# A change to a kernel

A Trainium2 kernel in raw Bass for eight cores. Each change is traced through the code before it is run; then its result is given, and at the end why.

## The inputs

From the reference program:

~~~python
D_MODEL = 2048
BATCH = 4
SEQ = 2048
DEPTH = 1
HEAD_DIM = 128
N_Q_HEADS = 8
N_KV_HEADS = 2
Q_PER_KV = N_Q_HEADS // N_KV_HEADS
ATTN_WIDTH = N_Q_HEADS * HEAD_DIM
KV_WIDTH = N_KV_HEADS * HEAD_DIM
FOURIER_GROUPS = 8
FOURIER_GROUP_DIM = 128
FOURIER_WIDTH = FOURIER_GROUPS * FOURIER_GROUP_DIM
MIX_WIDTH = ATTN_WIDTH + FOURIER_WIDTH
IN_WIDTH = ATTN_WIDTH + 2 * KV_WIDTH + FOURIER_WIDTH
Q_BLOCK = 128
GRID_W = 64
ROPE_THETA = 10000.0
ROPE_PAIRS = HEAD_DIM // 4
D_FF = 5632
CONV_WIDTH = 3
EPS = 1e-6
kernel_name = "hybrid_attn_fourier_convffn_encoder"
def setup_inputs(seed: int = 0) -> dict:
    key = jax.random.key(seed)
    ks = jax.random.split(key, 16)
    f32 = jnp.float32
    def nrm(k, shape, fan_in):
        return jax.random.normal(k, shape, f32) * (fan_in ** -0.5)
    def gain(k, shape):
        return 1.0 + 0.02 * jax.random.normal(k, shape, f32)
    return {
        "x": jax.random.normal(ks[0], (BATCH, SEQ, D_MODEL), f32),
        "norm1_g": gain(ks[1], (DEPTH, D_MODEL)),
        "w_in": nrm(ks[2], (DEPTH, D_MODEL, IN_WIDTH), D_MODEL),
        "q_norm_g": gain(ks[3], (DEPTH, HEAD_DIM)),
        "k_norm_g": gain(ks[4], (DEPTH, HEAD_DIM)),
        "w_fmix": nrm(ks[5], (DEPTH, FOURIER_GROUPS, FOURIER_GROUP_DIM, FOURIER_GROUP_DIM), FOURIER_GROUP_DIM),
        "attn_out_g": gain(ks[6], (DEPTH, ATTN_WIDTH)),
        "fourier_out_g": gain(ks[7], (DEPTH, FOURIER_WIDTH)),
        "w_out": nrm(ks[8], (DEPTH, MIX_WIDTH, D_MODEL), MIX_WIDTH),
        "norm2_g": gain(ks[9], (DEPTH, D_MODEL)),
        "w_up": nrm(ks[10], (DEPTH, D_MODEL, 2 * D_FF), D_MODEL),
        "conv_w": nrm(ks[11], (DEPTH, CONV_WIDTH, 2 * D_FF), CONV_WIDTH),
        "conv_b": 0.01 * jax.random.normal(ks[12], (DEPTH, 2 * D_FF), f32),
        "w_down": nrm(ks[13], (DEPTH, D_FF, D_MODEL), D_FF),
        "final_g": gain(ks[14], (D_MODEL,)),
    }
~~~

## The kernel

This version passes the check below. Parts that the changes do not touch are left out, as marked.

~~~python
import collections
from contextlib import ExitStack
import numpy as np
import ml_dtypes
import concourse.bass as bass
import concourse.mybir as mybir
from concourse.bass_utils import run_bass_kernel_spmd
F32 = mybir.dt.float32
BF16 = mybir.dt.bfloat16
F8 = mybir.dt.float8e4
AF = mybir.ActivationFunctionType
ALU = mybir.AluOpType
AX = mybir.AxisListType
D = 2048
S = 2048
T = 1024
NOWN = T + 2
NF = 257
UT = T + 4
HD = 128
NH = 8
# ... lines 22 to 28 stand in the diff
NST = 4
WK_AT = [0, 1, 2, 4, 6, 8, 10, 12, 14, 16]
WV_AT = [0, 2, 4, 8, 12, 16]
POSTS = [("k", t, 0) for t in range(8)] + [("q", t, 0) for t in range(9)]
for _t in range(8):
    POSTS += [("q", _t, 1), ("k", 8 + _t, 0)]
POSTS.append(("q", 8, 1))
ROPE_ROWS = [t if kind == "k" else (t if t < 8 else 16) for kind, t, _ in POSTS]
RING = [("post", p) for p in range(4, 17)] + [("f", t) for t in range(8)]
RING += [("post", p) for p in range(17, 34)] + [("fold", i) for i in range(16)]
RING_OF = {what: n for n, what in enumerate(RING)}
# ... lines 40 to 66 left out
    at = {p: [] for p in range(NPAIR + LAG)}
# ... lines 68 to 100 left out
FILL_AT, LATER_AT, FILL_USERS, FILL_USER = _fill_plan()
# ... lines 102 to 107 left out
FILL_FREED = []
# ... lines 109 to 122 left out
def fill_freed_dve(what):
    who, value = FILL_FREED[FILL_USER[what]]
# ... lines 125 to 132 left out
PW = [(0, 342), (342, 342), (684, 342)]
W0_TILES = [(4, (2,)), (5, (3,)), (6, (2,)), (0, (2, 3)), (1, (0,)), (2, (1,)), (3, (2,)), (7, (4, 5))]
W0_ADDS = {4: (1,), 5: (2,), 6: (3,), 0: (4, 5), 1: (6,), 2: (7,), 3: (8,), 7: (9, 10)}
N_W0 = 10
W_UNITS = [(dc, wi) for cbk, wi in ((1, 0), (1, 1), (1, 2), (2, 0), (3, 0), (2, 1), (3, 1), (2, 2), (3, 2))
# ... lines 138 to 140 left out
def _wout_plan():
    sums, squares, parts = [], [], []
    waiting, todo = [], []
    for m, (dc, wi) in enumerate(W_UNITS):
        now = []
        if len(waiting) > (1 if dc > 12 else 0):
            now.append(waiting.pop(0))
# ... lines 148 to 152 left out
        else:
            squares.append([])
            waiting.append((dc, wi))
        parts.append(todo[:3])
        del todo[:3]
    assert waiting == [(14, 2), (15, 2)] and not todo
    return sums, squares, parts
W_SUMS, W_SQUARES, W_PARTS = _wout_plan()
SQF_ORDER = [u for us in W_SQUARES for u in us]
SQF_AT = {u: i for i, u in enumerate(SQF_ORDER)}
SQF_RING = {}
for _u in SQF_ORDER:
    if _u[0]:
        SQF_RING[_u] = len(SQF_RING)
U2_VALUE = {(0, k): k + 1 for k in range(16)}
# ... lines 168 to 197 stand in the diff
    if col0 == 512:
        return [(0, 1, 0, 1), (1, 127, 511, -1)]
    return [(0, 128, 1024 - col0, -1)]
def z_first(t):
    return (128 * (t - 4), 1) if t >= 4 else (1 + 128 * (3 - t), 2)
class Mark:
    def __init__(self, sem):
        self.sem = sem
        self.n = 0
    def up(self):
        self.n += 1
        return self.n
def build_program():
    nc = bass.Bass("TRN2", target_bir_lowering=False)
    def dram(name, shape, dt=F32, kind="ExternalInput"):
        return nc.dram_tensor(name, list(shape), dt, kind=kind).ap()
# ... lines 214 to 234 left out
    wup_d = dram("wup", [128, 22 * 8192])
    wdn_d = dram("wdn", [128, 44 * 2048])
# ... lines 237 to 240 left out
    with es:
        arena = es.enter_context(nc.sbuf_tensor("arena", [128, ARENA_BYTES // 4], F32))
        psum = es.enter_context(nc.psum_tensor("psum", [128, 4096], F32))
        def sem(name):
            return es.enter_context(nc.semaphore(name))
        def at(off, nbytes, dtype=F32, shape=None, **dims):
            ap = arena[:, off // 4:(off + nbytes + 3) // 4]
            if dtype != F32:
                ap = ap.bitcast(dtype)
            return ap.rearrange(shape, **dims) if shape else ap
        def ps(bank, n=512, off=0):
            return psum[:, bank * 512 + off:bank * 512 + off + n]
# ... lines 253 to 256 left out
        R_SLOT, R_F, R_Q, R_MIX, R_A, R_C = 0, 49152, 81920, 114944, 147840, 207744
        slots = [at(R_SLOT + i * 16384, 16384, BF16) for i in range(3)]
        slots_kc = [s_.rearrange("p (k c) -> p k c", c=512) for s_ in slots]
        ident = at(R_C, 256, BF16)
        cw = at(R_C + 256, 1056)
        cb = at(R_C + 1312, 352)
# ... lines 263 to 314 left out
        wx = at(R_A, 16384, BF16)
        wx_kc = wx.rearrange("p (k c) -> p k c", c=512)
        hT = at(R_F, 16 * 4104, F32, "p (k t) -> p k t", t=1026)
        fcp = at(R_F + 6 * 4104, 4096)
        sqj = at(R_F + 6 * 4104 + 4096, 2048, BF16)
        acc = at(R_A + 44800, 4104)
        rT = at(R_A + 48904, 4104)
        sqf = [at(R_A + 53008 + i * 1376, 1376) for i in range(2)]
        sqb3 = [at(R_A + 55760 + i * 688, 688, BF16) for i in range(3)]
# ... lines 324 to 334 stand in the diff
        accd = at(R_A + 21504, 2048)
        accdb = at(R_A + 23552, 1024, BF16)
        rd = [at(R_A + 24576 + i * 2048, 2048) for i in range(3)]
        def post_src(p):
            kind, t, _ = POSTS[p]
# ... lines 340 to 345 left out
        def post_col(p):
            kind, t, _ = POSTS[p]
# ... lines 348 to 350 left out
        d_g1, d_gk, d_gq, d_id, d_small = (sem(n_) for n_ in ("d_g1", "d_gk", "d_gq", "d_id", "d_small"))
        d_stg = [sem(f"d_stg{i}") for i in range(4)]
        d_wk = [sem(f"d_wk{i}") for i in range(9)]
        d_wv = [sem(f"d_wv{i}") for i in range(5)]
        d_rope = [sem(f"d_rope{i}") for i in range(4)]
        d_win0, d_win1, d_win3, d_win4 = (sem(f"d_win{i}") for i in (0, 1, 3, 4))
# ... lines 357 to 372 stand in the diff
        s_zD, s_on, s_sqr, s_ssum, s_atm = (sem(n_) for n_ in ("s_zD", "s_on", "s_sqr", "s_ssum", "s_atm"))
        s_ems, s_fn, s_sqh, s_hss, s_hf = (sem(n_) for n_ in ("s_ems", "s_fn", "s_sqh", "s_hss", "s_hf"))
# ... lines 375 to 381 stand in the diff
            w3 = slots_kc[0]
            w2 = slots_kc[1]
            for k in range(16):
                e.wait_ge(s_xcv, k + 1)
                if k in WK_AT:
                    e.wait_ge(d_wk[WK_AT.index(k)], 16)
# ... lines 388 to 395 left out
                e.matmul(ps(7, 1, 8)[0:66, :], xsq[k % 4][:, T:T + 66], onec, start=False, stop=k == 15,
                         skip_group_check=True).then_inc(s_xst, 1)
# ... lines 398 to 403 left out
            for k in range(16):
                if k in WV_AT:
                    e.wait_ge(d_wv[WV_AT.index(k)], 16)
# ... lines 407 to 410 left out
            def ring_tile(n):
# ... lines 412 to 416 left out
                else:
                    before, j = RING[n - 5]
# ... lines 419 to 448 left out
            def tail(j):
                _, rows, heads = post_src(j)
# ... lines 451 to 667 left out
            def first_block(t):
                banks = dict(W0_TILES)[t]
                edge = t in (0, 7)
                c0, n = (1 + t * 128 if t else 0), (129 if edge else 128)
# ... lines 672 to 723 left out
            def norm_sum(dc, wi):
                c0, n = PW[wi]
                b = 6 + wi % 2
                q = 4 * wi + dc - 12
                if dc == 12:
                    e.wait_ge(s_accb, wi + 1)
                    e.matmul(ps(b, n), ones, accb[:, c0:c0 + n], start=True, stop=False)
                e.wait_ge(s_sqb, q + 1)
                e.matmul(ps(b, n), ones, sqb3[q % 3][:, 0:n], start=False, stop=dc == 15).then_inc(s_smm, 1)
            for m_, (dc, wi) in enumerate(W_UNITS):
                c0, n = PW[wi]
                if (dc, wi) == (4, 0):
                    e.wait_ge(d_wx, 16)
                elif (dc, wi) == (8, 0):
                    e.wait_ge(d_wo2, 16)
                elif (dc, wi) == (12, 0):
                    e.wait_ge(d_wo3, 16)
                e.wait_ge(s_wh, (6, 7, 8, 5)[m_] if m_ < 4 else N_W0 + m_ - 3)
                w = wx_kc if dc < 8 else slots_kc[0 if dc < 12 else 1]
                for fc in range(16):
                    m = e.matmul(ps(m_ % 4, n), w[:, fc, (dc % 4) * 128:(dc % 4 + 1) * 128], mixT[:, fc, c0:c0 + n],
                                 start=fc == 0, stop=fc == 15)
# ... lines 746 to 833 stand in the diff
            def last_sum(wv, j):
                if wv == 1:
                    e.wait_ge(s_fb, j + 1)
                    e.matmul(ps(5, 320), ones, sqb[j % 4][:, 0:320], start=j == 0, stop=j == 15).then_inc(s_fm, 1)
# ... lines 838 to 842 left out
            for dc in range(16):
                e.wait_ge(s_fh, 16 + dc - 5)
                last_mms(ps(FIN_RING[(16 + dc) % 6], 320), dc, 512, 320, 0, nch).then_inc(s_fd, 1)
# ... lines 846 to 865 left out
        def _(e):
# ... lines 867 to 896 left out
            def post(p):
                kind, t, _ = POSTS[p]
# ... lines 899 to 962 left out
            def out_norm(i):
# ... lines 964 to 966 left out
                e.activation(junkq, pout, AF.Square, accum_out=stat[:, c:c + 1], saturate=False,
                             scale=RT_1024).then_inc(s_astep, 1)
# ... lines 969 to 1002 left out
            def norm_root(wi):
                c0, n = PW[wi]
                e.wait_ge(s_smm, 4 * wi + 4)
                e.activation(rT[:, c0:c0 + n], ps(6 + wi % 2, n), AF.Ln, bias=epsc, scale=1.0 / D).then_inc(s_astep, 1)
                e.wait_ge(s_astep, step.up())
                e.activation(rT[:, c0:c0 + n], rT[:, c0:c0 + n], AF.Exp, scale=-0.5).then_inc(s_rT, 1)
            e.wait_ge(s_wh, N_W0)
            for m_, (dc, wi) in enumerate(W_UNITS):
# ... lines 1011 to 1013 left out
                for d_, w_ in W_SQUARES[m_]:
                    c0, n = PW[w_]
                    hv = hT[:, d_, c0:c0 + n]
                    if d_ == 0:
                        e.activation(acc[:, c0:c0 + n], hv, AF.Square)
                        continue
                    if d_ > 3:
                        e.wait_ge(s_wh, W_ADD[(d_, w_)])
# ... lines 1022 to 1024 left out
                    e.activation(sqf[i % 2][:, 0:n], hv, AF.Square).then_inc(s_sqf, 1)
                if dc >= 12:
                    c0, n = PW[wi]
                    q = 4 * wi + dc - 12
                    e.wait_ge(s_wh, W_ADD[(dc, wi)])
                    if q >= 3:
# ... lines 1031 to 1051 stand in the diff
                e.activation(rd[wv][:, 0:n], ps(bank, n), AF.Ln, bias=epsc, scale=1.0 / D).then_inc(s_astep, 1)
                e.wait_ge(s_astep, step.up())
                e.activation(rd[wv][:, 0:n], rd[wv][:, 0:n], AF.Exp, scale=-0.5).then_inc(s_rd, 1)
            for dc in range(16):
# ... lines 1056 to 1058 left out
                e.activation(accd if dc == 0 else sqd[dc % 3], hT[:, dc, 1:513], AF.Square).then_inc(s_fq, 1)
            for dc in range(16):
# ... lines 1061 to 1066 left out
                e.activation(sqb[dc % 4][:, 0:320], hT[:, dc, 513:833], AF.Square).then_inc(s_fb, 1)
# ... lines 1068 to 1081 left out
        def _(e):
# ... lines 1083 to 1109 left out
            def post(p):
                bank, rows, heads = post_src(p)
                n = heads * 128
                _, r = post_ss(p)
# ... lines 1114 to 1268 left out
            def first_add(t):
                banks = dict(W0_TILES)[t]
                edge = t in (0, 7)
                c0, n = (1 + t * 128 if t else 0), (129 if edge else 128)
                for i, value in enumerate(W0_ADDS[t]):
                    a, b = (2 * i, 2 * i + 2) if edge else (0, 4)
                    hv = hT[:, a:b, c0:c0 + n]
# ... lines 1276 to 1312 left out
            def norm_part(wi, k):
                c0, n = PW[wi]
                dst, src, r_ = u2T[:, k, c0:c0 + n], hT[:, k, c0:c0 + n], rT[:, c0:c0 + n]
                if wi == 1:
                    dst = u2T[:, k, c0:c0 + 346].rearrange("p (s c) -> p s c", c=173)[:, :, 0:171]
                    src, r_ = src.rearrange("p (s c) -> p s c", c=171), r_.rearrange("p (s c) -> p s c", c=171)
                elif wi == 2:
                    dst = u2T[:, k, c0 + 2:c0 + 2 + n]
# ... lines 1321 to 1325 left out
                if (wi, k) == (1, 15):
                    e.wait_ge(s_u2, U2_VALUE[(1, 15)])
                    for to, at_ in ((513, 515), (514, 512)):
                        e.tensor_scalar(u2T[:, :, to:to + 1], u2T[:, :, at_:at_ + 1], hm[:, 1:2], None,
                                        ALU.mult).then_inc(s_u2, 1)
            e.wait_ge(d_small, 80)
            for m_, (dc, wi) in enumerate(W_UNITS):
                c0, n = PW[wi]
                hv = hT[:, dc, c0:c0 + n]
                if dc == 12:
                    e.wait_ge(s_acc, SQF_RING[(11, wi)] + 1)
                    e.tensor_copy(accb[:, c0:c0 + n], acc[:, c0:c0 + n]).then_inc(s_accb, 1)
                e.wait_ge(s_wu, m_ + 1)
                if wi == 0:
                    e.wait_ge(d_hx[dc], 16)
                e.tensor_tensor(hv, ps(m_ % 4, n), hv, ALU.add).then_inc(s_wh, 1)
                for d_, w_ in W_SQUARES[m_]:
                    if d_ == 0:
                        continue
                    s0, n_ = PW[w_]
                    i = SQF_RING[(d_, w_)]
                    if i:
                        e.wait_ge(s_acc, i)
                    e.wait_ge(s_sqf, i + 1)
                    e.tensor_tensor(acc[:, s0:s0 + n_], acc[:, s0:s0 + n_], sqf[i % 2][:, 0:n_],
# ... lines 1351 to 1381 stand in the diff
                e.tensor_tensor(hv, ps(FIN_RING[m_ % 6], (dc1 - dc0) * n).rearrange("p (d t) -> p d t", t=n), hv,
                                ALU.add).then_inc(s_fh, 1)
            def square_sum(j):
# ... lines 1385 to 1387 left out
                e.tensor_tensor(accd if j < 15 else accdb, accd, sqd[j % 3], ALU.add).then_inc(s_fa, 1)
            def scale_out(dc, wv):
                t0, n = FIN_W[wv]
                hv = hT[:, dc, 1 + t0:1 + t0 + n]
# ... lines 1392 to 1395 left out
                e.scalar_tensor_tensor(hv, hv, gFT[:, dc:dc + 1], rd[wv][:, 0:n], ALU.mult, ALU.mult).then_inc(s_y, 1)
# ... lines 1397 to 1418 left out
        def _(e):
            def weights(dst, src, done):
                e.dma_start(out=dst, in_=src, max_dma_last_dim=8192).then_inc(done, 16)
# ... lines 1422 to 1430 left out
            def table(r):
# ... lines 1432 to 1436 left out
                e.tensor_tensor(ropet[r % 4], ropet[r % 4], gq_bc if POSTS[r][0] == "q" else gk_bc,
                                ALU.mult).then_inc(s_rpm, 1)
# ... lines 1439 to 1446 left out
            weights(slots[2], win_d[:, 8192:2 * 8192], d_win1)
# ... lines 1448 to 1450 left out
            weights(slots[2], win_d[:, 3 * 8192:4 * 8192], d_win3)
            e.dma_start(out=wfb, in_=wf_d).then_inc(d_wf, 16)
            e.wait_ge(s_tile, tile_value(("fold", 15)))
            weights(slots[2], wout_d[:, 0:8192], d_wo0)
            e.wait_ge(s_z, 32)
            weights(wx, wout_d[:, 8192:2 * 8192], d_wx)
# ... lines 1457 to 1483 stand in the diff
            for k in (0, 2):
                e.dma_start(out=stg[k], in_=xo_d[:, k * NOWN:(k + 1) * NOWN]).then_inc(d_stg[k], 16)
            for k in range(4, 16):
                e.wait_ge(s_sq, k - 3)
# ... lines 1488 to 1532 left out
            def result(dc0, dc1, wv):
                t0, n = FIN_W[wv]
# ... lines 1535 to 1555 left out
def _const_tables(half):
    own, mir, oth, halo = _token_order(half)
    slots = np.concatenate([mir, oth])
# ... lines 1559 to 1570 left out
    for par in range(2):
        i = 2 * kk + par
        ang = 2.0 * np.pi * ((jj[:, None] * i[None, :]) % S) / S
        sg = np.where((jj + par) % 2 == 1, 1.0 - 2.0 * half, 1.0)[:, None] * (1.0 - 2.0 * par)
# ... lines 1575 to 1588 left out
    return np.concatenate([cc, ns], axis=1).astype(ml_dtypes.bfloat16)
# ... lines 1590 to 1592 left out
def _tile_rows(w, ncols_blk):
# ... lines 1594 to 1596 left out
    a = w.reshape(nk, 128, nb, ncols_blk).transpose(1, 2, 0, 3)
    return np.ascontiguousarray(a).reshape(128, nb * nk * ncols_blk)
def prep_inputs(x, norm1_g, w_in, q_norm_g, k_norm_g, w_fmix, attn_out_g, fourier_out_g, w_out, norm2_g,
# ... lines 1600 to 1603 left out
    w_out0 = np.asarray(w_out, f32)[0]
    w_up0 = np.asarray(w_up, f32)[0]
    w_dn0 = np.asarray(w_down, f32)[0]
    conv_w0 = np.asarray(conv_w, f32)[0]
# ... lines 1608 to 1623 stand in the diff
    ccs = _channel_dft()
    ident = np.eye(128, dtype=f32).astype(ml_dtypes.bfloat16)
    tabs = [_const_tables(0), _const_tables(1)]
    common = {
        "ccs": ccs, "ident": ident,
        "g1T": np.ascontiguousarray(np.asarray(norm1_g, f32)[0].reshape(16, 128).T),
        "g2T": np.ascontiguousarray(np.asarray(norm2_g, f32)[0].reshape(16, 128).T),
        "gFT": np.ascontiguousarray(np.asarray(final_g, f32).reshape(16, 128).T),
        "gaT": np.ascontiguousarray(np.asarray(attn_out_g, f32)[0].reshape(8, 128).T), "gfT": np.ascontiguousarray(np.asarray(fourier_out_g, f32)[0].reshape(8, 128).T),
        "gq2": _with_swap(q_norm_g), "gk2": _with_swap(k_norm_g),
        "cb": cb_t, "wf": wf_t, "win": win_t, "wout": wout_t, "wup": wup_t, "wdn": wdn_t,
    }
    in_maps = []
    for c in range(8):
        b, half = c // 2, c % 2
# ... lines 1639 to 1654 left out
def kernel(**inputs):
# ... lines 1656 to 1661 left out
    for c in range(8):
        b, half = c // 2, c % 2
# ... lines 1664 to 1666 left out
~~~

## The check

Each version is built for the chip and then run in the instruction-level simulator with its race detector on. The run must end, and the outputs must be finite and agree with the reference within bounds. A version can fail by a data race, a semaphore race, a deadlock, NaN or inf, wrong values, a read of memory that it has not written, or a refusal by the build. The simulator fills memory that was never written with NaN and refuses most reads of bytes that still belong to an earlier tile.

## Change 1, to the kernel above

~~~diff
--- before.py
+++ after.py
@@ -22,7 +22,7 @@
 DFF = 5632
 NCH = DFF // 128
 EPS = 1e-6
-FFB = [(0, 12), (12, 12), (24, 12), (36, 8)]
+BLOCKS = [(0, 4), (4, 8), (12, 8), (20, 8), (28, 8), (36, 8)]
 SCALE = 1.0 / float(np.sqrt(HD))
 RT_HD = 1.0 / float(np.sqrt(HD))
 RT_1024 = 1.0 / float(np.sqrt(1024))
@@ -168,30 +168,46 @@
 U2_VALUE.update({(1, k): 17 + k for k in range(16)})
 U2_VALUE["edges"] = 34
 U2_VALUE.update({(2, k): 35 + k for k in range(16)})
-UD_LOADS = []
-UD_STEPS = []
-for _fb, (_c0, _n) in enumerate(FFB):
-    _first = _c0 // 2 + (1 if _fb else 0)
-    for _b in range(_first, (_c0 + _n) // 2):
-        UD_STEPS.append(("up", _b))
-    if _fb < 3:
-        UD_STEPS.append(("up", (_c0 + _n) // 2))
-    UD_STEPS.append(("down", _fb))
-for _kind, _i in UD_STEPS:
-    UD_LOADS += [("up", _i, 0)] if _kind == "up" else [("down", _i, q) for q in range(4 if _i < 3 else 2)]
-UD_AT = {w: r for r, w in enumerate(UD_LOADS)}
+PRODUCTS = ("m1", "m6", "m7", "m5", "m2", "m3", "m4")
+QUADS = ("11", "12", "21", "22")
+TAPS = [QUADS] + [("22", "11", "12", "21")] * (NCH - 1)
+def product_value(c, name):
+    return QUADS.index(name) + 1 if c == 0 else 4 + 7 * (c - 1) + PRODUCTS.index(name) + 1
+def tap_value(c, quad):
+    return 4 * c + TAPS[c].index(quad) + 1
+def conv_value(c, quad):
+    return 8 * c + 2 * TAPS[c].index(quad) + 2
+def sum_value(c, quad):
+    return 3 * (c - 1) + ("22", "12", "21").index(quad) + 1
+N_DOWN = 32 * (len(BLOCKS) - 1)
+DOWN_PLACES = (0, 2, 4, 5, 3)
+def _down_plan():
+    plan = {c: [] for c in range(NCH)}
+    n = 0
+    for b in range(1, len(BLOCKS)):
+        c0, size = BLOCKS[b]
+        counts = [4] * size if b < len(BLOCKS) - 1 else [5, 5, 5, 5, 5, 5, 2, 0]
+        for i, count in enumerate(counts):
+            for place in sorted(DOWN_PLACES[:count]):
+                plan[c0 + i].append((place, n))
+                n += 1
+    assert n == N_DOWN
+    return plan
+DOWN_PLAN = _down_plan()
+def down_at(c, place):
+    return [n for p, n in DOWN_PLAN[c] if p == place]
+def down_loads_at(c):
+    return [n // 4 + 1 for _, n in DOWN_PLAN[c] if n % 4 == 0 and 2 <= n // 4 + 1 < N_DOWN // 4]
+def down_col(load):
+    c0, n = BLOCKS[load // 8]
+    return c0 * 2048 + (load % 8) * n * 256
+def last_col(q):
+    return BLOCKS[-1][0] * 2048 + q * BLOCKS[-1][1] * 512
+def act_slot(c):
+    return c % 16
 FIN_W = ((0, 512), (512, 320), (832, 192))
 FIN_RING = (6, 7, 0, 1, 2, 3)
 Y_AFTER = (2, 2, 3, 3, 3, 3, 2, 0)
-def ud_slot(r):
-    return (2 + r) % 3
-def ud_value(r):
-    return 16 * (r // 3 + 1)
-def down_col(fb, q):
-    c0, n = FFB[fb]
-    return (c0 * 4 + q * n) * 512
-def act_slot(c):
-    return c % 16
 def own_map(col0):
     if col0 < 512:
         return [(0, 128, 512 + col0, 1)]
@@ -324,11 +340,28 @@
         accb = at(R_A + 57824, 2052, BF16)
         u2T = at(R_A, 32 * UT, BF16, "p (k t) -> p k t", t=UT)
         actT = at(R_MIX, 32768, BF16, "p (c t) -> p c t", t=1024)
-        tmps = [at(R_A + 32 * UT + i * 4112, 4112) for i in range(2)]
-        sg = at(R_A + 32 * UT + 8224, 4096)
-        tmp3 = [t_[:, 0:1026].rearrange("p (w c) -> p w c", c=342) for t_ in tmps]
-        tmp2 = [t_.rearrange("p (s c) -> p s c", c=514)[:, :, 0:512] for t_ in tmps]
-        sg2 = sg.rearrange("p (s c) -> p s c", c=512)
+        u_a = [[u2T[:, 8 * j:8 * j + 8, 514 * i:514 * i + 514] for j in range(2)] for i in range(2)]
+        t_a = [at(R_A + 32896 + i * 8224, 8224, BF16, "p (k t) -> p k t", t=514) for i in range(3)]
+        S1, S2, S4 = t_a
+        S3 = u_a[1][0]
+        up_w = [at(R_SLOT + 32768 + i * 8192, 8192, BF16, "p (q k c) -> p q k c", q=4, c=128) for i in range(2)]
+        T1, T2, T4 = (at(R_SLOT + i * 2048, 2048, BF16, "p (k c) -> p k c", c=128) for i in range(3))
+        down_w = [at(R_SLOT + 8192 + i * 4096, 4096, BF16, "p (j c) -> p j c", c=256) for i in range(2)]
+        last_w = [at(R_SLOT + off, 8192, BF16, "p (j c) -> p j c", c=512) for off in (8192, 32768, 40960, 0)]
+        gate, value = (at(R_SLOT + 16384 + i * 4096, 4096, F32, "p (h t) -> p h t", h=2) for i in range(2))
+        m1s = [at(R_SLOT + 24576 + i * 2064, 2064, F32, "p (s c) -> p s c", c=258) for i in range(2)]
+        u2s = at(R_SLOT + 28704, 2064, F32, "p (s c) -> p s c", c=258)
+        ws = at(R_A + 57568, 2064, F32, "p (s c) -> p s c", c=258)
+        def group(g):
+            return psum[:, 1024 * g:1024 * g + 1024].rearrange("p (s c) -> p s c", c=512)[:, :, 0:258]
+        def quad_src(c, quad):
+            if c == 0:
+                return group(QUADS.index(quad))
+            return {"11": group(0), "12": m1s[c % 2], "21": u2s, "22": ws}[quad]
+        def quad_dst(quad):
+            return (gate if quad[1] == "1" else value)[:, int(quad[0]) - 1].rearrange("p (s c) -> p s c", c=256)
+        def quad_channel(c, quad):
+            return c if quad[1] == "1" else NCH + c
         sqd = [at(R_A + i * 2048, 2048) for i in range(3)]
         sqb = [at(R_A + 6144 + i * 768, 768, BF16) for i in range(4)]
         hg = at(R_A + 9216, 12288, F32, "p (k t) -> p k t", t=192)
@@ -357,16 +390,18 @@
         d_wf, d_dft, d_ccs, d_rk, d_gain = (sem(n_) for n_ in ("d_wf", "d_dft", "d_ccs", "d_rk", "d_gain"))
         d_wo0, d_wx, d_wo2, d_wo3 = (sem(n_) for n_ in ("d_wo0", "d_wx", "d_wo2", "d_wo3"))
         d_hx = [sem(f"d_hx{i}") for i in range(16)]
-        d_ud = [sem(f"d_ud{i}") for i in range(3)]
+        d_up = [sem(f"d_up{i}") for i in range(2)]
+        d_dn = [sem(f"d_dn{i}") for i in range(2)]
+        d_last = [sem(f"d_last{i}") for i in range(4)]
         d_y = [sem(f"d_y{i}") for i in range(4)]
         s_xst, s_tile, s_trn, s_ab = (sem(n_) for n_ in ("s_xst", "s_tile", "s_trn", "s_ab"))
         s_s, s_pv, s_z, s_om = (sem(n_) for n_ in ("s_s", "s_pv", "s_z", "s_om"))
-        s_w0, s_wu, s_smm, s_up, s_dn = (sem(n_) for n_ in ("s_w0", "s_wu", "s_smm", "s_up", "s_dn"))
+        s_w0, s_wu, s_smm, s_m, s_dn = (sem(n_) for n_ in ("s_w0", "s_wu", "s_smm", "s_m", "s_dn"))
         s_fd, s_fs, s_fm = (sem(n_) for n_ in ("s_fd", "s_fs", "s_fm"))
         s_sq, s_r1, s_fev, s_r, s_tail = (sem(n_) for n_ in ("s_sq", "s_r1", "s_fev", "s_r", "s_tail"))
         s_foc, s_abe, s_exp, s_zA = (sem(n_) for n_ in ("s_foc", "s_abe", "s_exp", "s_zA"))
         s_afin, s_eroot, s_fnm, s_hroot = (sem(n_) for n_ in ("s_afin", "s_eroot", "s_fnm", "s_hroot"))
-        s_sqf, s_sqb, s_rT, s_ct, s_sg = (sem(n_) for n_ in ("s_sqf", "s_sqb", "s_rT", "s_ct", "s_sg"))
+        s_sqf, s_sqb, s_rT, s_m1, s_ct, s_sg = (sem(n_) for n_ in ("s_sqf", "s_sqb", "s_rT", "s_m1", "s_ct", "s_sg"))
         s_fq, s_fb, s_rd, s_astep = (sem(n_) for n_ in ("s_fq", "s_fb", "s_rd", "s_astep"))
         s_const, s_xcv, s_v1, s_fevD = (sem(n_) for n_ in ("s_const", "s_xcv", "s_v1", "s_fevD"))
         s_qn, s_rot, s_qr, s_fo, s_fold = (sem(n_) for n_ in ("s_qn", "s_rot", "s_qr", "s_fo", "s_fold"))
@@ -375,7 +410,8 @@
         s_wh, s_acc, s_accb, s_u2 = (sem(n_) for n_ in ("s_wh", "s_acc", "s_accb", "s_u2"))
         s_cv, s_act, s_dh, s_fh, s_fa, s_y, s_vstep = (sem(n_) for n_ in ("s_cv", "s_act", "s_dh", "s_fh", "s_fa",
                                                                          "s_y", "s_vstep"))
-        s_rpm = sem("s_rpm")
+        s_ts, s_u2s, s_ws, s_quad, s_tv = (sem(n_) for n_ in ("s_ts", "s_u2s", "s_ws", "s_quad", "s_tv"))
+        s_rpm, s_tp = sem("s_rpm"), sem("s_tp")
         block = es.enter_context(nc.Block())
         @block.tensor
         def _(e):
@@ -746,88 +782,113 @@
                 m.then_inc(s_wu, 1)
                 for unit in W_SUMS[m_]:
                     norm_sum(*unit)
-            def up_sweep(c, gv, wi):
-                c0 = 342 * wi
-                w = slots[ud_slot(UD_AT[("up", c // 2, 0)])].rearrange("p (k j c) -> p k j c", j=4, c=128)
+            def first_quad(quad, half):
+                i, j = int(quad[0]) - 1, int(quad[1]) - 1
+                c0 = 514 * i + 256 * half
                 for k in range(16):
-                    if c == 0:
-                        if (wi, gv) == (0, 0):
-                            if k == 9:
-                                norm_sum(14, 2)
-                                norm_sum(15, 2)
-                            if k == 0 or k > 8:
-                                e.wait_ge(s_u2, U2_VALUE[(1, max(k, 8))])
-                        elif (wi, gv, k) == (1, 0, 0):
-                            e.wait_ge(s_u2, U2_VALUE["edges"])
-                        elif (wi, gv) == (2, 0):
-                            e.wait_ge(s_u2, U2_VALUE[(2, k)])
-                    m = e.matmul(ps(3 * gv + wi, 344), w[:, k, 2 * (c % 2) + gv, :], u2T[:, k, c0:c0 + 344],
-                                 start=k == 0, stop=k == 15)
-                if wi == 2:
-                    m.then_inc(s_up, 1)
-            def up_block(b):
-                r = UD_AT[("up", b, 0)]
-                e.wait_ge(d_ud[ud_slot(r)], ud_value(r))
-                for c in (2 * b, 2 * b + 1):
-                    if c == 0:
-                        e.wait_ge(s_wh, N_W0 + len(W_UNITS) - 3)
-                        for wi in range(3):
-                            for gv in range(2):
-                                if (wi, gv) == (0, 1):
-                                    e.wait_ge(s_wh, N_W0 + len(W_UNITS))
-                                up_sweep(c, gv, wi)
-                        continue
-                    for gv in range(2):
-                        e.wait_ge(s_cv, 4 * (c - 1) + 2 * gv + 2)
-                        for wi in range(3):
-                            up_sweep(c, gv, wi)
-            def down_block(fb):
-                cbase, nch = FFB[fb]
-                e.wait_ge(s_act, cbase + nch)
-                for q in range(4):
-                    r = UD_AT[("down", fb, q)]
-                    w = slots[ud_slot(r)][:, 0:nch * 512].rearrange("p (j c) -> p j c", c=512)
-                    e.wait_ge(d_ud[ud_slot(r)], ud_value(r))
-                    for i in range(8):
-                        n = 32 * fb + 8 * q + i
-                        if n >= 2:
-                            e.wait_ge(s_dh, n - 1)
-                        t0 = 512 * (i % 2)
-                        for j in range(nch):
-                            m = e.matmul(ps(6 + n % 2), w[:, j, (i // 2) * 128:(i // 2 + 1) * 128],
-                                         actT[:, act_slot(cbase + j), t0:t0 + 512], start=j == 0, stop=j == nch - 1)
-                        m.then_inc(s_dn, 1)
-            for kind, i in UD_STEPS:
-                if kind == "up":
-                    up_block(i)
-                elif i < 3:
-                    down_block(i)
-            cbase, nch = FFB[3]
-            def last_w(dc):
-                r = UD_AT[("down", 3, dc // 8)]
-                w4 = slots[ud_slot(r)].rearrange("p (q j c) -> p q j c", q=2, c=512)
-                return w4[:, (dc // 4) % 2]
+                    if (quad, half) == ("11", 0):
+                        if k == 0:
+                            e.wait_ge(s_u2, U2_VALUE[(0, 15)])
+                        if k == 9:
+                            norm_sum(14, 2)
+                            norm_sum(15, 2)
+                    elif (quad, half) == ("21", 0):
+                        e.wait_ge(s_u2, U2_VALUE[(2, k)])
+                    m = e.matmul(group(QUADS.index(quad))[:, half, :], up_w[0][:, 2 * (k // 8) + j, k % 8, :],
+                                 u2T[:, k, c0:c0 + 258], start=k == 0, stop=k == 15)
+                if half == 1:
+                    m.then_inc(s_m, 1)
+            e.wait_ge(d_up[0], 16)
+            e.wait_ge(s_wh, N_W0 + len(W_UNITS))
+            first_quad("11", 0)
+            first_quad("12", 0)
+            e.wait_ge(s_u2, U2_VALUE["edges"])
+            first_quad("11", 1)
+            first_quad("12", 1)
+            first_quad("21", 0)
+            first_quad("22", 0)
+            first_quad("21", 1)
+            first_quad("22", 1)
+            def product(g, tokens, weights, first, last):
+                for k in range(8):
+                    for h in range(2):
+                        m = e.matmul(group(g)[:, h, :], weights[:, k, :], tokens[:, k, 256 * h:256 * h + 258],
+                                     start=first and k == 0, stop=last and k == 7, skip_group_check=True)
+                m.then_inc(s_m, 1)
+            def down_tile(n):
+                load = n // 4
+                cbase, nch = BLOCKS[n // 32]
+                if n % 4 == 0:
+                    e.wait_ge(d_dn[load % 2], 16 * (load // 2 + 1))
+                if n % 32 == 0:
+                    e.wait_ge(s_act, 2 * (cbase + nch))
+                if n >= 2:
+                    e.wait_ge(s_dh, n - 1)
+                w = down_w[load % 2]
+                c0, t0 = 128 * (n // 2 % 2), 512 * (n % 2)
+                for j in range(nch):
+                    m = e.matmul(ps(6 + n % 2), w[:, j, c0:c0 + 128], actT[:, act_slot(cbase + j), t0:t0 + 512],
+                                 start=j == 0, stop=j == nch - 1)
+                m.then_inc(s_dn, 1)
+            for c in range(1, NCH):
+                w = up_w[c % 2]
+                e.wait_ge(d_up[c % 2], 16 * (c // 2 + 1))
+                e.wait_ge(s_cv, conv_value(c - 1, "11"))
+                product(0, u_a[0][0], w[:, 0], True, False)
+                for n in down_at(c, 0):
+                    down_tile(n)
+                if c == 1:
+                    e.wait_ge(s_ts, 2)
+                    e.wait_ge(s_cv, conv_value(0, "12"))
+                else:
+                    e.wait_ge(s_quad, sum_value(c - 1, "12"))
+                e.wait_ge(s_tv, 2 * c)
+                product(1, S2, T2, True, False)
+                if c == 1:
+                    e.wait_ge(s_ts, 3)
+                    e.wait_ge(s_cv, conv_value(0, "21"))
+                else:
+                    e.wait_ge(s_quad, sum_value(c - 1, "21"))
+                e.wait_ge(s_tp, 2 * c - 1)
+                product(2, S3, w[:, 1], True, False)
+                for n in down_at(c, 2):
+                    down_tile(n)
+                e.wait_ge(s_u2s, c)
+                product(1, S1, T1, False, False)
+                for n in down_at(c, 3):
+                    down_tile(n)
+                e.wait_ge(s_m1, c)
+                product(0, u_a[0][1], w[:, 2], False, True)
+                for n in down_at(c, 4):
+                    down_tile(n)
+                if c == 1:
+                    e.wait_ge(s_ts, 4)
+                e.wait_ge(s_quad, sum_value(c, "22"))
+                product(1, S4, w[:, 3], False, True)
+                for n in down_at(c, 5):
+                    down_tile(n)
+                e.wait_ge(s_ws, c)
+                e.wait_ge(s_tp, 2 * c)
+                product(2, u_a[1][1], T4, False, True)
+            cbase, nch = BLOCKS[-1]
             def last_mms(out, dc, t0, n, j0, j1):
-                w3_ = last_w(dc)
                 for j in range(j0, j1):
-                    m = e.matmul(out, w3_[:, j, (dc % 4) * 128:(dc % 4 + 1) * 128],
+                    m = e.matmul(out, last_w[dc // 4][:, j, (dc % 4) * 128:(dc % 4 + 1) * 128],
                                  actT[:, act_slot(cbase + j), t0:t0 + n], start=j == 0, stop=j == nch - 1)
                 return m
-            r = UD_AT[("down", 3, 0)]
-            e.wait_ge(d_ud[ud_slot(r)], ud_value(r))
-            e.wait_ge(s_dh, 96)
-            e.wait_ge(s_act, NCH - 1)
+            e.wait_ge(d_last[0], 16)
+            e.wait_ge(s_dh, N_DOWN)
+            e.wait_ge(s_act, 2 * (NCH - 1))
             for dc in range(4):
                 if dc == 2:
-                    e.wait_ge(s_cv, 4 * (NCH - 1) + 2)
+                    e.wait_ge(s_cv, conv_value(NCH - 1, "11"))
                 last_mms(ps(FIN_RING[dc]), dc, 0, 512, 0, nch - 1)
-            e.wait_ge(s_act, NCH)
+            e.wait_ge(s_act, 2 * NCH)
             for dc in range(4):
                 last_mms(ps(FIN_RING[dc]), dc, 0, 512, nch - 1, nch).then_inc(s_fd, 1)
             for dc in range(4, 16):
-                if dc == 8:
-                    r = UD_AT[("down", 3, 1)]
-                    e.wait_ge(d_ud[ud_slot(r)], ud_value(r))
+                if dc % 4 == 0:
+                    e.wait_ge(d_last[dc // 4], 16)
                 if dc >= 6:
                     e.wait_ge(s_fh, dc - 5)
                 last_mms(ps(FIN_RING[dc % 6]), dc, 0, 512, 0, nch).then_inc(s_fd, 1)
@@ -1031,21 +1092,42 @@
                         e.wait_ge(s_smm, q - 2)
                     e.activation(sqb3[q % 3][:, 0:n], hT[:, dc, c0:c0 + n], AF.Square).then_inc(s_sqb, 1)
             norm_root(2)
+            def tap(c, quad):
+                ch = quad_channel(c, quad)
+                if c:
+                    e.wait_ge(s_act, 2 * (c - 1) + int(quad[0]))
+                e.activation(quad_dst(quad), quad_src(c, quad)[:, :, 1:257], AF.Identity, bias=cb[:, ch:ch + 1],
+                             scale=cw[:, 3 * ch + 1:3 * ch + 2]).then_inc(s_ct, 1)
+            def silu(c, quad):
+                e.wait_ge(s_cv, conv_value(c, quad))
+                e.activation(quad_dst(quad), quad_dst(quad), AF.Silu).then_inc(s_sg, 1)
             e.wait_ge(d_small, 80)
-            for c in range(NCH):
-                for gv in range(2):
-                    ch = gv * NCH + c
-                    e.wait_ge(s_up, 2 * c + gv + 1)
-                    if c:
-                        if gv:
-                            e.wait_ge(s_act, c)
-                        else:
-                            e.wait_ge(s_sg, c)
-                    pf3 = psum[:, 1536 * gv:1536 * gv + 1536].rearrange("p (w c) -> p w c", c=512)
-                    e.activation(tmp3[gv], pf3[:, :, 1:343], AF.Identity, bias=cb[:, ch:ch + 1],
-                                 scale=cw[:, 3 * ch + 1:3 * ch + 2]).then_inc(s_ct, 1)
-                e.wait_ge(s_cv, 4 * c + 2)
-                e.activation(sg2, tmp2[0], AF.Silu).then_inc(s_sg, 1)
+            for quad in QUADS:
+                e.wait_ge(s_m, product_value(0, quad))
+                tap(0, quad)
+            silu(0, "11")
+            silu(0, "21")
+            for c in range(1, NCH):
+                if c > 1:
+                    silu(c - 1, "11")
+                    e.wait_ge(s_quad, sum_value(c - 1, "21"))
+                    tap(c - 1, "21")
+                e.wait_ge(s_m, product_value(c, "m1"))
+                if c > 2:
+                    e.wait_ge(s_cv, conv_value(c - 2, "12"))
+                e.activation(m1s[c % 2], group(0), AF.Copy).then_inc(s_m1, 1)
+                if c > 1:
+                    silu(c - 1, "21")
+                e.wait_ge(s_quad, sum_value(c, "22"))
+                tap(c, "22")
+                e.wait_ge(s_m, product_value(c, "m2"))
+                tap(c, "11")
+                e.wait_ge(s_quad, sum_value(c, "12"))
+                tap(c, "12")
+            silu(NCH - 1, "11")
+            e.wait_ge(s_quad, sum_value(NCH - 1, "21"))
+            tap(NCH - 1, "21")
+            silu(NCH - 1, "21")
             e.activation(dmy[0:1, 1:2], onec[0:1], AF.Exp)
             def final_root(wv, bank):
                 n = FIN_W[wv][1]
@@ -1351,31 +1433,82 @@
                                     ALU.add).then_inc(s_acc, 1)
                 for part in W_PARTS[m_]:
                     norm_part(*part)
+            def weight_sums(c):
+                w = up_w[c % 2]
+                e.wait_ge(d_up[c % 2], 16 * (c // 2 + 1))
+                if c > 1:
+                    e.wait_ge(s_m, product_value(c - 1, "m5"))
+                e.tensor_tensor(T1, w[:, 1], w[:, 0], ALU.subtract).then_inc(s_tv, 1)
+                e.wait_ge(s_tv, 2 * c - 1)
+                e.tensor_tensor(T2, w[:, 3], T1, ALU.subtract).then_inc(s_tv, 1)
+            weight_sums(1)
             for k in range(16):
                 norm_part(2, k)
-            def conv(c):
-                for gv in range(2):
-                    ch = gv * NCH + c
-                    pf3 = psum[:, 1536 * gv:1536 * gv + 1536].rearrange("p (w c) -> p w c", c=512)
-                    e.wait_ge(s_ct, 2 * c + gv + 1)
-                    e.scalar_tensor_tensor(tmp3[gv], pf3[:, :, 0:342], cw[:, 3 * ch:3 * ch + 1], tmp3[gv], ALU.mult,
-                                           ALU.add).then_inc(s_cv, 1)
-                    e.wait_ge(s_cv, 4 * c + 2 * gv + 1)
-                    e.scalar_tensor_tensor(tmp3[gv], pf3[:, :, 2:344], cw[:, 3 * ch + 2:3 * ch + 3], tmp3[gv], ALU.mult,
-                                           ALU.add).then_inc(s_cv, 1)
-                e.wait_ge(s_cv, 4 * c + 4)
-                e.wait_ge(s_sg, c + 1)
-                e.tensor_tensor(actT[:, act_slot(c), :].rearrange("p (s c) -> p s c", c=512), tmp2[1], sg2,
+            def conv(c, quad):
+                ch = quad_channel(c, quad)
+                src, dst = quad_src(c, quad), quad_dst(quad)
+                e.wait_ge(s_ct, tap_value(c, quad))
+                e.scalar_tensor_tensor(dst, src[:, :, 0:256], cw[:, 3 * ch:3 * ch + 1], dst, ALU.mult,
+                                       ALU.add).then_inc(s_cv, 1)
+                e.wait_ge(s_cv, conv_value(c, quad) - 1)
+                e.scalar_tensor_tensor(dst, src[:, :, 2:258], cw[:, 3 * ch + 2:3 * ch + 3], dst, ALU.mult,
+                                       ALU.add).then_inc(s_cv, 1)
+            def gated(c, i):
+                e.wait_ge(s_cv, conv_value(c, f"{i + 1}2"))
+                e.wait_ge(s_sg, 2 * c + i + 1)
+                e.tensor_tensor(actT[:, act_slot(c), 512 * i:512 * i + 512], value[:, i], gate[:, i],
                                 ALU.mult).then_inc(s_act, 1)
-            for kind, i in UD_STEPS:
-                if kind == "up":
-                    conv(2 * i)
-                    conv(2 * i + 1)
-                elif i < 3:
-                    for n in range(32 * i, 32 * i + 32):
-                        hv = hT[:, (n // 2) % 16, 1 + 512 * (n % 2):513 + 512 * (n % 2)]
-                        e.wait_ge(s_dn, n + 1)
-                        e.tensor_tensor(hv, ps(6 + n % 2), hv, ALU.add).then_inc(s_dh, 1)
+            def down_adds(c, place):
+                for n in down_at(c, place):
+                    hv = hT[:, (n // 2) % 16, 1 + 512 * (n % 2):513 + 512 * (n % 2)]
+                    e.wait_ge(s_dn, n + 1)
+                    e.tensor_tensor(hv, ps(6 + n % 2), hv, ALU.add).then_inc(s_dh, 1)
+            e.wait_ge(s_u2, U2_VALUE[(2, 15)])
+            e.tensor_tensor(S1, u_a[1][0], u_a[1][1], ALU.add).then_inc(s_ts, 1)
+            e.wait_ge(s_ts, 1)
+            e.tensor_tensor(S2, S1, u_a[0][0], ALU.subtract).then_inc(s_ts, 1)
+            conv(0, "11")
+            conv(0, "12")
+            gated(0, 0)
+            e.wait_ge(s_m, product_value(0, "21"))
+            e.tensor_tensor(S3, u_a[0][0], u_a[1][0], ALU.subtract).then_inc(s_ts, 1)
+            conv(0, "21")
+            conv(0, "22")
+            e.tensor_tensor(S4, u_a[0][1], S2, ALU.subtract).then_inc(s_ts, 1)
+            for c in range(1, NCH):
+                if c > 1:
+                    e.wait_ge(s_m, product_value(c - 1, "m4"))
+                    e.tensor_tensor(u2s, group(2), u2s, ALU.add).then_inc(s_quad, 1)
+                    conv(c - 1, "12")
+                    gated(c - 1, 0)
+                    down_adds(c - 1, 5)
+                    conv(c - 1, "21")
+                down_adds(c, 0)
+                e.wait_ge(s_m, product_value(c, "m6"))
+                e.wait_ge(s_m1, c)
+                e.tensor_tensor(u2s, group(1), m1s[c % 2], ALU.add).then_inc(s_u2s, 1)
+                gated(c - 1, 1)
+                e.wait_ge(s_m, product_value(c, "m7"))
+                e.tensor_tensor(ws, group(2), m1s[c % 2], ALU.add).then_inc(s_ws, 1)
+                down_adds(c, 2)
+                e.wait_ge(s_m, product_value(c, "m5"))
+                e.wait_ge(s_ws, c)
+                e.tensor_tensor(ws, group(1), ws, ALU.add).then_inc(s_quad, 1)
+                down_adds(c, 3)
+                conv(c, "22")
+                conv(c, "11")
+                down_adds(c, 4)
+                e.wait_ge(s_m, product_value(c, "m3"))
+                e.tensor_tensor(m1s[c % 2], group(1), m1s[c % 2], ALU.add).then_inc(s_quad, 1)
+                if c + 1 < NCH:
+                    weight_sums(c + 1)
+            c = NCH - 1
+            e.wait_ge(s_m, product_value(c, "m4"))
+            e.tensor_tensor(u2s, group(2), u2s, ALU.add).then_inc(s_quad, 1)
+            conv(c, "12")
+            gated(c, 0)
+            conv(c, "21")
+            gated(c, 1)
             def last_add(m_, dc0, dc1, t0, n):
                 hv = hT[:, dc0:dc1, 1 + t0:1 + t0 + n]
                 e.wait_ge(s_fd, m_ + 1)
@@ -1457,27 +1590,53 @@
             e.wait_ge(s_om, 4)
             weights(slots[0], wout_d[:, 2 * 8192:3 * 8192], d_wo2)
             weights(slots[1], wout_d[:, 3 * 8192:4 * 8192], d_wo3)
-            for r, (kind, i, q) in enumerate(UD_LOADS):
-                dst = slots[ud_slot(r)]
-                if r == 0:
-                    e.wait_ge(s_w0, N_W0)
-                elif r == 1:
-                    e.wait_ge(s_wu, W_UNITS.index((11, 2)) + 1)
-                elif r == 2:
-                    e.wait_ge(s_wu, len(W_UNITS))
-                else:
-                    before, b, q_ = UD_LOADS[r - 3]
-                    if before == "up":
-                        e.wait_ge(s_up, 4 * b + 4)
-                    else:
-                        e.wait_ge(s_dn, 32 * b + 8 * q_ + 8)
-                if kind == "up":
-                    weights(dst, wup_d[:, i * 8192:(i + 1) * 8192], d_ud[ud_slot(r)])
-                elif i < 3:
-                    n = FFB[i][1] * 512
-                    weights(dst[:, 0:n], wdn_d[:, down_col(i, q):down_col(i, q) + n], d_ud[ud_slot(r)])
-                else:
-                    weights(dst, wdn_d[:, down_col(3, 2 * q):down_col(3, 2 * q) + 8192], d_ud[ud_slot(r)])
+            def up_load(c):
+                weights(up_w[c % 2].rearrange("p q k c -> p (q k c)"), wup_d[:, c * 4096:(c + 1) * 4096], d_up[c % 2])
+            def down_load(load):
+                n = BLOCKS[load // 8][1] * 256
+                weights(down_w[load % 2].rearrange("p j c -> p (j c)")[:, 0:n],
+                        wdn_d[:, down_col(load):down_col(load) + n], d_dn[load % 2])
+            def last_load(q):
+                weights(last_w[q].rearrange("p j c -> p (j c)"), wdn_d[:, last_col(q):last_col(q) + 4096], d_last[q])
+            def third_sum(c):
+                e.wait_ge(s_tv, 2 * c - 1)
+                e.tensor_tensor(up_w[c % 2][:, 1], up_w[c % 2][:, 3], up_w[c % 2][:, 1],
+                                ALU.subtract).then_inc(s_tp, 1)
+            def fourth_sum(c):
+                e.wait_ge(s_tv, 2 * c)
+                if c > 1:
+                    e.wait_ge(s_m, product_value(c - 1, "m4"))
+                e.tensor_tensor(T4, up_w[c % 2][:, 2], T2, ALU.subtract).then_inc(s_tp, 1)
+            e.wait_ge(s_w0, N_W0)
+            up_load(0)
+            up_load(1)
+            e.wait_ge(s_wu, W_UNITS.index((11, 2)) + 1)
+            down_load(0)
+            down_load(1)
+            third_sum(1)
+            fourth_sum(1)
+            e.wait_ge(s_m, product_value(0, "22"))
+            up_load(2)
+            for c in range(1, NCH):
+                for load in down_loads_at(c):
+                    e.wait_ge(s_dn, 4 * (load - 1))
+                    down_load(load)
+                if c + 1 < NCH:
+                    third_sum(c + 1)
+                if c + 2 < NCH:
+                    e.wait_ge(s_m, product_value(c, "m3"))
+                    up_load(c + 2)
+                elif c + 2 == NCH:
+                    e.wait_ge(s_dn, N_DOWN)
+                    last_load(0)
+                    e.wait_ge(s_m, product_value(c, "m3"))
+                    last_load(1)
+                if c + 1 < NCH:
+                    fourth_sum(c + 1)
+            e.wait_ge(s_m, product_value(NCH - 1, "m3"))
+            last_load(2)
+            e.wait_ge(s_m, product_value(NCH - 1, "m4"))
+            last_load(3)
         @block.sync
         def _(e):
             e.dma_start(out=g1T, in_=g1_d).then_inc(d_g1, 16)
@@ -1608,16 +1767,15 @@
     conv_b0 = np.asarray(conv_b, f32)[0]
     win_t = _tile_rows(w_in0, 512)
     wout_t = _tile_rows(w_out0, 512)
-    g = w_up0[:, :DFF].reshape(16, 128, NCH, 128)
-    v = w_up0[:, DFF:].reshape(16, 128, NCH, 128)
-    gv = np.stack([g, v], axis=3)
-    gv = gv.reshape(16, 128, 22, 2, 2, 128)
-    wup_t = np.ascontiguousarray(gv.transpose(1, 2, 0, 3, 4, 5)).reshape(128, 22 * 8192)
+    g = w_up0[:, :DFF].reshape(2, 8, 128, NCH, 128)
+    v = w_up0[:, DFF:].reshape(2, 8, 128, NCH, 128)
+    gv = np.stack([g, v], axis=1)
+    wup_t = np.ascontiguousarray(gv.transpose(3, 4, 0, 1, 2, 5)).reshape(128, NCH * 4096)
     parts = []
-    wd = w_dn0.reshape(NCH, 128, 4, 512)
-    for (cbase, nch) in FFB:
-        for q in range(4):
-            parts.append(np.ascontiguousarray(wd[cbase:cbase + nch, :, q, :].transpose(1, 0, 2)).reshape(128, nch * 512))
+    for n, (cbase, nch) in enumerate(BLOCKS):
+        size = 512 if n == len(BLOCKS) - 1 else 256
+        wd = w_dn0[cbase * 128:(cbase + nch) * 128].reshape(nch, 128, D // size, size)
+        parts.append(np.ascontiguousarray(wd.transpose(1, 2, 0, 3)).reshape(128, nch * D))
     wdn_t = np.concatenate(parts, axis=1)
     wf_t = np.ascontiguousarray(np.asarray(w_fmix, f32)[0].transpose(1, 0, 2)).reshape(128, 1024)
     cb_t = np.ascontiguousarray(conv_b0.reshape(88, 128).T)
~~~

### Trace

1. Hunks in order.
 - `FFB` becomes `BLOCKS`, six blocks; the first has 4 chunks.
 - The UD plan becomes value functions (`product_value`, `tap_value`, `conv_value`, `sum_value`) and `DOWN_PLAN`, `DOWN_PLACES`.
 - SBUF views: `S1, S2, S4`, `S3` over `u_a[1][0]`, `up_w`, `T1, T2, T4`, `down_w`, `last_w`, `gate/value`, `m1s`, `u2s`, `ws`; PSUM `group(g)` is banks 2g and 2g+1.
 - Semaphores: `d_up`, `d_dn`, `d_last`, `s_m`, `s_m1`, `s_ts`, `s_u2s`, `s_ws`, `s_quad`, `s_tv`, `s_tp`.
 - Tensor engine: `first_quad` for chunk 0, seven products per later chunk, down tiles between them.
 - Scalar: taps, Silu, copy of M1. Vector: weight sums, token sums, convs, gating, down adds. GpSimd: loads and `third_sum`, `fourth_sum`.
 - Host: `wup` and `wdn` layouts.

2. Is the algebra right? A11..A22 are `u_a[i][j]`, and the weights `w[:, 0..3]` are B11, B12, B21, B22. T1=B12-B11, T2=B22-T1, T3=B22-B12 in place of B12, T4=B21-T2. S1=A21+A22, S2=S1-A11, S3=A11-A21, S4=A12-S2. Group 0 is M1+M2 = C11. `ws` ends as M1+M7+M6+M5 = C22, `m1s` as M1+M6+M5+M3 = C12, and `u2s` as M1+M6+M7+M4 = C21, since the negated T4 is added. The PE order m1, m6, m7, m5, m2, m3, m4 matches `PRODUCTS`. The algebra closes.

3. Chunk 0: does S3 overwrite A21 while quad 22 still reads it? The Vector wait is `product_value(0, "21")` = 3, and quad 22's second half follows that increment. But `gated(0, 0)` comes first and waits `s_sg` ≥ 1; Scalar issues `silu(0, "11")` only after its loop has waited `product_value(0, "22")` = 4. So S3 follows quad 22.

4. Chunk 0's groups cover all eight banks. The wait `s_wh >= N_W0 + len(W_UNITS)` frees banks 0 to 3. Quad 21 waits for every `U2_VALUE[(2, k)]`, hence for `norm_root(2)`, before quad 22 takes banks 6 and 7. Columns 0 to 513 need `"edges"` (34), waited before the second halves. This closes.

5. Tap and conv counts for c ≥ 1: Scalar issues 22, 11, 12, then 21 in the next trip; Vector convs run in the same order. `conv_value(c, quad)` = 8c + 2·index + 2 agrees. `sum_value` order 22, 12, 21 agrees with `ws`, `m1s`, `u2s`. `m1s[c % 2]` is rewritten after `conv_value(c - 2, "12")`. No fault.

6. Weight sums: is T2 free when `weight_sums(c + 1)` rewrites it? Vector has then waited for m3(c), so m6(c)'s read is over. GpSimd's `fourth_sum(c)` also reads T2; its `s_tp` value 2c is awaited only before m4(c), after m3(c). The load that `weight_sums(3)` awaits, `up_load(3)`, is issued ahead of `fourth_sum(2)`. For c = 2 no printed wait orders that read before the rewrite. In time there are six products between, so an actual overlap is unlikely, but an ordering is missing: a possible data race.

7. Down tiles, plan first. For b = 1, `c0, size` = (4, 8) and counts are 4, so places are `sorted((0, 2, 4, 5))`. Chunk 4 gets tile 0 at place 0, tile 1 at 2, tile 2 at 4, tile 3 at 5. Total 4·32 + 5·6 + 2 = 160 = `N_DOWN`; the assertion holds.

8. What does tile 0 wait for? In `down_tile(0)`, `cbase, nch = BLOCKS[0]` = (0, 4), and `if n % 32 == 0: e.wait_ge(s_act, 2 * (cbase + nch))` asks `s_act` ≥ 8. The tensor engine reaches it at c = 4 in
`product(0, u_a[0][0], w[:, 0], True, False)` then `for n in down_at(c, 0): down_tile(n)`, that is after m1(4) and before m6(4).

9. Who raises `s_act` to 8? Only `gated` raises it, once per call, in the order (0,0), (0,1), (1,0), (1,1), (2,0), (2,1), (3,0), (3,1). The eighth is `gated(3, 1)`. In Vector's loop at c = 4 the sequence is: the `u2s` sum after m4(3), `conv(3, "12")`, `gated(3, 0)` raising `s_act` to 7, the empty `down_adds(3, 5)`, `conv(3, "21")`, then `down_adds(4, 0)`, then `e.wait_ge(s_m, product_value(c, "m6"))`, the `u2s` sum, and only then `gated(c - 1, 1)`.

10. Can Vector reach `gated(3, 1)`? `down_adds(4, 0)` runs with n = 0 and waits `s_dn` ≥ 1, which tile 0's last matmul would raise. Even past that, it waits `product_value(4, "m6")`, a product issued after tile 0 in the same tensor-engine program. Tile 0 waits for `s_act` ≥ 8. The cycle is closed: tile 0 → `gated(3, 1)` → `s_dn` ≥ 1 and m6(4) → tile 0. The Trainium skill's page on debugging hangs lists unsatisfiable dependencies as a usual cause of kernel-level hangs; this is one.

11. Might a different program position escape it? The waits sit in each engine's own instruction stream, so no other order can rescue them. Tile 0 is the first down tile, so no earlier trip offers an increment of `s_dn`. `s_act` stands at 7 on every schedule. The same occurs at c = 12 for tile 32: `2 * (4 + 8)` = 24 needs `gated(11, 1)`, again behind place 0.

12. Remaining places. GpSimd at c = 42 waits `s_dn >= N_DOWN` ahead of `fourth_sum(43)`; the last two tiles sit in chunk 42 at places 0 and 2, so that wait alone is no cycle. `last_load(3)` covers the T buffers after m4(43). Host `wdn` columns agree with `down_col`: `c0 * 2048 + q * n * 256`, and `last_col` with 512 columns. `wup` is (chunk, k half, gate/value, k, column), matching `2 * (k // 8) + j`.

13. Two findings. The missing T2 ordering depends on how accesses are ordered and would need GpSimd to fall several products behind. The cycle at c = 4 is certain: the tensor engine stops at `s_act` ≥ 8 with Vector stopped at `s_dn` ≥ 1. The forecast is a deadlock, with a data race on T2 as the less likely first report.

Verdict before the run: it deadlocks (chance of passing: 3 in 100).

### Result

The version failed with a data race.

~~~text
RaceCondition: Single-core race (core 0)
WRITE(arena) without proper synchronization with prior op READ(arena) which is Pool instruction #67, but this WRITE is only synchronized with Pool instructions through #66.
Prior Instruction I-17572 :  PL TensorTensor out=[dt.bfloat16@arena_set+2048:[[106240, 128], [1, 1024]]] in=[dt.bfloat16@arena_set+22528:[[106240, 128], [1, 1024]], dt.bfloat16@arena_set+1024:[[106240, 128], [1, 1024]]] op=AluOpType.subtract  update:S[s_tp]++1
Current Instruction I-15303 : DVE TensorTensor out=[dt.bfloat16@arena_set+1024:[[106240, 128], [1, 1024]]] in=[dt.bfloat16@arena_set+19456:[[106240, 128], [1, 1024]], dt.bfloat16@arena_set:[[106240, 128], [1, 1024]]] op=AluOpType.subtract  update:S[s_tv]++1
~~~

## Trying a fix

Step 6 found it: Pool #67 is `fourth_sum` of an odd chunk (22528, `up_w[1][:, 2]`) reading `T2` at 1024; the DVE write is the next `weight_sums`. It must wait on `s_tp`, before `T1`, also covering `up_load`; `last_load(2)` needs it too. Steps 8-10's cycle is mended.

~~~diff
--- before.py
+++ after.py
@@ -821,6 +821,6 @@
                 if n % 4 == 0:
                     e.wait_ge(d_dn[load % 2], 16 * (load // 2 + 1))
-                if n % 32 == 0:
-                    e.wait_ge(s_act, 2 * (cbase + nch))
+                if n % 32 < 2:
+                    e.wait_ge(s_act, 2 * (cbase + nch) - 1 + n % 32)
                 if n >= 2:
                     e.wait_ge(s_dh, n - 1)
@@ -1439,4 +1439,5 @@
                 if c > 1:
                     e.wait_ge(s_m, product_value(c - 1, "m5"))
+                    e.wait_ge(s_tp, 2 * (c - 1))
                 e.tensor_tensor(T1, w[:, 1], w[:, 0], ALU.subtract).then_inc(s_tv, 1)
                 e.wait_ge(s_tv, 2 * c - 1)
@@ -1635,4 +1636,5 @@
                     fourth_sum(c + 1)
             e.wait_ge(s_m, product_value(NCH - 1, "m3"))
+            e.wait_ge(s_tp, 2 * (NCH - 1))
             last_load(2)
             e.wait_ge(s_m, product_value(NCH - 1, "m4"))
~~~

`fourth_sum(c - 1)` precedes everything Pool needs from `weight_sums(c)`, so the new wait makes no cycle. Through `s_tv` it also orders the weight read before `up_load`. Tile 0 reads only columns 0 to 511, complete at `s_act` 7; tile 1 runs after m7, where `gated(3, 1)` can give 8. The remaining risks are a later ordering fault the early stop hid, and bf16 rounding in the summed operands against bounds not printed. Chance of passing: 82 in 100.

The patched version failed with a data race.

~~~text
RaceCondition: Single-core race (core 0)
WRITE(arena) without proper synchronization with prior op READ(arena) which is DVE instruction #626, but this WRITE is only synchronized with DVE instructions through #625.
Prior Instruction I-15322 : DVE TensorScalarPtr out=[dt.float32@arena_set+4608:[[53120, 128], [1, 512]]] in=[dt.float32@arena_set+7178:[[53120, 128], [258, 2], [1, 256]], dt.float32@arena_set+52005:[[53120, 128], [1, 1]], dt.float32@arena_set+4608:[[53120, 128], [1, 512]]] op0=AluOpType.mult reverse0=False op1=AluOpType.add reverse1=False apply_transpose=False is_tensor_scalar_addr=False is_scalar_tensor_tensor=True is_tensor_tensor_scan=False negate_second_output=False  update:S[s_cv]++1
[cut]
~~~

### A second try, on top of the first

The first fault is gone; one it hid now shows. DVE #626 reads 7178, which is `u2s` from column 2, and writes 4608, `gate[:, 1]`: the second instruction of `conv(c - 1, "21")`. The writer's line is cut. It knows #625, the first instruction, whose `s_cv` count Vector awaited. That points to Vector's next `u2s` write, the `group(1)` sum; the only other writers of `gate[:, 1]` are `tap` and `silu`, ordered by `s_act` and `conv_value`. The m6 and `s_m1` waits carry nothing later than `s_quad` of "12" and "21", both ahead of `conv(c - 1, "21")`. Queue order alone is not accepted, so the sum must await that convolution's last count. The `ws`, `m1s` and `T1` rewrites already follow awaited counts.

~~~diff
--- before.py
+++ after.py
@@ -1488,4 +1488,5 @@
                 e.wait_ge(s_m, product_value(c, "m6"))
                 e.wait_ge(s_m1, c)
+                e.wait_ge(s_cv, conv_value(c - 1, "21"))
                 e.tensor_tensor(u2s, group(1), m1s[c % 2], ALU.add).then_inc(s_u2s, 1)
                 gated(c - 1, 1)
~~~

Both instructions of `conv(c - 1, "21")` precede the wait in Vector's program in every trip, chunk 0 included, where the count is 6, so it cannot deadlock. It orders the read of `u2s` before the rewrite. Recounting the other rewrites in the loop found none resting on queue order alone. What remains untested is everything after this trip: the down tiles, the closing loads, and rounding of the bf16 sums. Chance of passing: 83 in 100.

The patched version passed the check.

The run confirms that the deadlock and both races are gone; the patched version was not run on a chip. It cures them and gives up the overlap of `T1` with `fourth_sum(c - 1)`. The `s_act` edit and the `last_load(2)` wait were never tested alone. "the only other writers" is false: later `conv` calls write `gate[:, 1]` behind `s_ct`. "nothing later than `s_quad`" fails where place 0 starts a block: tile 0 awaits `gated(3, 0)`, still ahead of `conv(3, "21")`.

## Why change 1 failed

The deciding rule is the first message's: a rewrite by another engine needs an awaited count that shows the reader complete, directly or through a chain of waits, and a load issued behind that reader does not by itself show it. The Trainium skill's overview agrees that unsynchronised engines sharing memory are a real hazard. A late Pool read could take the new T2 on a chip too, though that timing was not run.

The second fault has the same rule inside one engine: the check wants an awaited count or an explicit drain even where Vector's one queue holds both the read and the rewrite. The read of `u2s` stands ahead of the rewrite in Vector's in-order queue, and no run shows that a chip would get this pair wrong, so this one wait may do no more than satisfy the check.

Before the change neither T2 nor `u2s` existed. The convolution buffers `tmp3` were refilled by Scalar only after `s_sg` or `s_act`.

The trace in hindsight. Step 13 went wrong. It ranked the race as one that "would need GpSimd to fall several products behind", assuming a report needs an actual overlap. The detector objects to the missing order itself, and the pair is met when `weight_sums(c + 1)` ends trip 1, three trips before the stop at c = 4. Step 6 had already found the unordered T2 read, but illustrated it with c = 2 only and passed over chunk 1.

Step 5 ended with "No fault." after checking `m1s`. It did not ask which awaited count orders the last read of `u2s` before the next chunk's `group(1)` sum rewrites it, and the second run stopped there.

Step 12 passed the closing loads without asking what orders `last_load(2)` after the read of `up_w[1][:, 2]` by `fourth_sum(43)`; m3(43) does not await it.

The deadlock of steps 8 to 11 holds from the printed waits, though no run reached it. The patched version does not have it: tile 0 asks for `s_act` ≥ 7, which `gated(3, 0)` gives before `down_adds(4, 0)`, and tile 1, which needs 8, stands behind m7.

To carry over. When a scratch buffer is rewritten, by the engine that reads it or by another, find the awaited count, or on the reader's own engine the explicit drain, that shows that reader complete, directly or through other engines' waits, before the first rewrite, and rank a missing one by where the program reaches it, not by how likely the overlap looks.
